# A change to a kernel

A Trainium2 kernel in raw Bass. Each change is traced through the code before it is run; then its result is given, and at the end why.

## The inputs

From the reference program:

~~~python
D_MODEL = 1024
BATCH = 1
SEQ = 1024
DEPTH = 1
DEC_BATCH = 1
DEC_SEQ = 32
PAST_LEN = 2048
CHUNK = 64
Q_BLOCK = 128
EPS = 1e-6
SB_HEADS = 8
SB_DIM = 64
SB_W = SB_HEADS * SB_DIM
MLA_HEADS = 8
MLA_NOPE = 64
MLA_ROPE = 32
MLA_V = 64
Q_RANK = 384
KV_RANK = 256
ROPE_THETA = 10000.0
MLA_W = MLA_HEADS * MLA_V
MIX_W = SB_W + MLA_W
SPLITS = (SB_W, 2 * SB_W, 3 * SB_W, 3 * SB_W + Q_RANK, 3 * SB_W + Q_RANK + KV_RANK)
IN_COLS = 3 * SB_W + Q_RANK + KV_RANK + MLA_ROPE
N_GROUPS = 4
EXP_PER_GROUP = 8
N_EXPERTS = N_GROUPS * EXP_PER_GROUP
TOP_K = 2
D_EXPERT = 256
kernel_name = 'streaming_hybrid_sb_mla_hmoe'
_drawn_inputs = setup_inputs
def setup_inputs(seed: int = 0) -> dict:
    key = jax.random.key(seed)
    ks = iter(jax.random.split(key, 48))
    f32 = jnp.float32
    def nrm(shape, scale=1.0):
        return jax.random.normal(next(ks), shape, f32) * scale
    def gain(n):
        return 1.0 + nrm((DEPTH, n), 0.05)
    D = D_MODEL
    return {
        'x_prompt': nrm((BATCH, SEQ, D)),
        'x_sample': nrm((DEC_BATCH, DEC_SEQ, D)),
        'cache_sb_k': nrm((DEPTH, DEC_BATCH, PAST_LEN, SB_HEADS, SB_DIM)),
        'cache_sb_v': nrm((DEPTH, DEC_BATCH, PAST_LEN, SB_HEADS, SB_DIM)),
        'cache_mla_ckv': nrm((DEPTH, DEC_BATCH, PAST_LEN, KV_RANK)),
        'cache_mla_kpe': nrm((DEPTH, DEC_BATCH, PAST_LEN, MLA_ROPE)),
        'c_prompt': nrm((BATCH, D)),
        'c_sample': nrm((DEC_BATCH, D)),
        'w_ada': nrm((DEPTH, D, 6 * D), 0.5 * D ** -0.5),
        'b_ada': nrm((DEPTH, 6 * D), 0.02),
        'g_mix': gain(D),
        'w_in': nrm((DEPTH, D, IN_COLS), D ** -0.5),
        'g_sb_q': gain(SB_DIM),
        'g_sb_k': gain(SB_DIM),
        'g_qa': gain(Q_RANK),
        'w_qb': nrm((DEPTH, Q_RANK, MLA_HEADS * (MLA_NOPE + MLA_ROPE)), Q_RANK ** -0.5),
        'g_kva': gain(KV_RANK),
        'w_kvb': nrm((DEPTH, KV_RANK, MLA_HEADS * (MLA_NOPE + MLA_V)), KV_RANK ** -0.5),
        'g_mq_nope': gain(MLA_NOPE),
        'g_mk_nope': gain(MLA_NOPE),
        'g_mq_pe': gain(MLA_ROPE),
        'g_mk_pe': gain(MLA_ROPE),
        'w_out': nrm((DEPTH, MIX_W, D), MIX_W ** -0.5),
        'g_ffn': gain(D),
        'w_rg': nrm((DEPTH, D, N_GROUPS), D ** -0.5),
        'b_rg': nrm((DEPTH, N_GROUPS), 0.01),
        'w_re': nrm((DEPTH, D, N_EXPERTS), D ** -0.5),
        'b_re': nrm((DEPTH, N_EXPERTS), 0.01),
        'w_gate': nrm((DEPTH, N_EXPERTS, D, D_EXPERT), D ** -0.5),
        'w_up': nrm((DEPTH, N_EXPERTS, D, D_EXPERT), D ** -0.5),
        'w_down': nrm((DEPTH, N_EXPERTS, D_EXPERT, D), D_EXPERT ** -0.5),
    }
def setup_inputs(seed=0):
    import zlib
    import numpy as np
    out = dict(_drawn_inputs(seed))
    spreads = {}
    factors = {'cache_sb_k': 5.928,
     'cache_mla_ckv': 5.691,
     'cache_mla_kpe': 8.0,
     'g_sb_q': 8.0,
     'g_qa': 8.0,
     'w_qb': 2.675,
     'g_mq_nope': 8.0,
     'g_mk_nope': 8.0,
     'g_mq_pe': 8.0,
     'g_ffn': 3.109,
     'b_rg': 8.0,
     'b_re': 8.0}
    for name, (base, spread) in spreads.items():
        noise = np.random.default_rng([zlib.crc32(name.encode()), seed]).standard_normal(out[name].shape)
        drawn = base * np.exp(spread * noise) if base else spread * noise
        out[name] = __import__('jax').numpy.asarray(drawn.astype(out[name].dtype))
    for name, factor in factors.items():
        out[name] = (out[name] * factor).astype(out[name].dtype)
    return out
~~~

## The kernel

This version passes the check below. Parts that the changes do not touch are left out, as marked.

~~~python
from contextlib import ExitStack
import numpy as np
import concourse.bass as bass
from concourse import mybir
F32 = mybir.dt.float32
BF16 = mybir.dt.bfloat16
U32 = mybir.dt.uint32
I32 = mybir.dt.int32
ALU = mybir.AluOpType
ACT = mybir.ActivationFunctionType
AX = mybir.AxisListType
P = 128
D = 1024
KD = D // P
SEQ, DEC, PAST = 1024, 32, 2048
PT = SEQ // P
NT = PT + 1
# ... lines 18 to 24 left out
SBW = SBH * SBD
# ... lines 26 to 28 left out
NG, EPG, NE, DE = 4, 8, 32, 256
SB_SCALE = SBD ** -0.5
MLA_SCALE = MK ** -0.5
PTILES = PAST // P
SKEYS = PAST + DEC
REGION = 9 * P
PAD = TOK
# ... lines 36 to 41 stand in the diff
               ("g_mk_pe", ROPE), ("g_kva", KR), ("g_qa", QR), ("b_rg", NG), ("b_re", NE)):
    ROWS[_n] = (_at, _at + _w)
# ... lines 44 to 47 left out
class Steps:
    def __init__(self, engine, sem):
        self.engine, self.sem, self.base, self.n, self.total = engine, sem, 0, 0, 0
    def __call__(self, ins):
        ins.then_inc(self.sem, 1)
        self.n += 1
        self.engine.wait_ge(self.sem, self.base + self.n)
# ... lines 55 to 63 left out
class Memory:
    def __init__(self, nc, stack):
        self.nc, self.stack = nc, stack
    def sb(self, name, shape, dt=F32):
        t = self.stack.enter_context(self.nc.sbuf_tensor(name, shape, dt))
        return t
    def ps(self, name, shape, dt=F32):
        return self.stack.enter_context(self.nc.psum_tensor(name, shape, dt))
    def sems(self, names):
        made = [self.nc.alloc_semaphore(n) for n in names.split()]
        USED.extend(made)
        return made
USED = []
def load_queries(nc, g, sp, t):
    b, rows = t % 2, slice(t * P, (t + 1) * P)
# ... lines 79 to 83 left out
def load_keys(nc, g, sp, t):
    b, rows = t % 2, slice(t * P, (t + 1) * P)
# ... lines 86 to 90 left out
def phase_a(nc, io, g):
    with ExitStack() as stack:
        m = Memory(nc, stack)
        COLS, CHUNKS = 2 * D, 4
        KC = KD // CHUNKS
        BLOCKS = COLS // 512
        CT = 512 // P
# ... lines 98 to 103 left out
        late = m.sb("wa_late", [P, 2, KC, COLS])
# ... lines 105 to 119 left out
        def _(sp):
# ... lines 121 to 134 left out
        def _(pool):
# ... lines 136 to 145 left out
            for h in range(MH):
                late = g.hidden[:, h, 0:SEQ].rearrange("p (i c n) -> p i c n", c=2, n=P // 2)[:, :, 1, :]
# ... lines 148 to 153 left out
        def _(act):
# ... lines 155 to 166 left out
        def _(pe):
# ... lines 168 to 197 left out
        def _(dve):
# ... lines 199 to 212 left out
            for name in ("g_mq_nope", "g_mq_pe"):
                part = g.rows[:, slice(*ROWS[name])]
# ... lines 215 to 220 left out
            for j in range(BLOCKS):
                at = j * CT
# ... lines 223 to 231 left out
def phase_b(nc, io, g):
    with ExitStack() as stack:
# ... lines 234 to 253 left out
        TA, TB, X = (m.ps(n, [P, 512]) for n in ("b_TA", "b_TB", "b_X"))
# ... lines 255 to 263 left out
        row = {n: g.rows[:, a:b] for n, (a, b) in ROWS.items()}
# ... lines 265 to 268 left out
        def tiles(engine, body, steps=None):
# ... lines 270 to 285 left out
        def _(sp):
# ... lines 287 to 337 left out
            for t in range(2):
                rows = slice(t * P, (t + 1) * P)
# ... lines 340 to 346 left out
        def _(pe):
# ... lines 348 to 383 left out
            def body(i):
                T, first = width(i), isinstance(i, int) and i == 0
# ... lines 386 to 808 left out
def phase_cd(nc, io, g):
    with ExitStack() as stack:
# ... lines 811 to 814 left out
        small = g.rest[:, PTILES * SBW:]
# ... lines 816 to 837 left out
        BLOCKS, CT = 4, 4
        wa = g.key_region.rearrange("p (b n) -> p b n", b=2)
        S, M = (m.ps(n, [P, 512]) for n in ("c_S", "c_M"))
        wa_in = g.wa_in
        sum_mm, sum_out, mod_mm, mod_done = m.sems("c_sum_mm c_sum_out c_mod_mm c_mod_done")
        A, B, C, DB, E, F = (m.ps(n, [P, 512]) for n in ("c_A", "c_B", "c_C", "c_D", "c_E", "c_F"))
# ... lines 844 to 854 left out
        def tiles(engine, parts, steps=None):
# ... lines 856 to 1253 left out
def phase_e(nc, io, g):
    with ExitStack() as stack:
# ... lines 1256 to 1267 left out
        T = [m.ps(n, [P, 512]) for n in ("e_TA", "e_TB", "e_TC")]
# ... lines 1269 to 1278 left out
        def fills(n):
            t = UNITS[n][0]
            blocks = [(hh, j) for hh in range(2) for j in range(t + 1)]
# ... lines 1282 to 1295 left out
        def _(sp):
# ... lines 1297 to 1308 left out
        def _(pool):
# ... lines 1310 to 1315 left out
            def left(n):
                t, p = UNITS[n]
                for hh in range(2):
                    part = stick[:, n % 2, hh, 0:(t + 1) * P]
                    pool.wait_ge(tanh_done, 2 * n + 1 + hh)
                    nc.gpsimd.tensor_scalar(part, part, -0.5, 0.5, ALU.mult, ALU.add).then_inc(left_done, 1)
            def scale(n):
                t, p = UNITS[n]
                W = (t + 1) * P
                pool.wait_ge(rec_done, n + 1)
                for hh in range(2):
                    part = w[:, hh, weights_at(n):weights_at(n) + W]
# ... lines 1328 to 1346 left out
        def _(pe):
            def sticks(n):
# ... lines 1349 to 1352 left out
                at = scores_at(t, 0)
# ... lines 1354 to 1364 left out
            def latents(n):
                t, p = UNITS[n]
                b, W = t % 2, (t + 1) * P
                at = scores_at(t, 1)
# ... lines 1369 to 1393 left out
            def latents_turned(n):
                for i, blocks in enumerate(fills(n)):
                    at = weights_at(n)
# ... lines 1397 to 1434 left out
        def _(act):
            def tanhs(n):
                t, p = UNITS[n]
                W, at = (t + 1) * P, scores_at(t, 0)
# ... lines 1439 to 1452 left out
            def exponents(n):
                t, p = UNITS[n]
                W, at = (t + 1) * P, scores_at(t, 1)
# ... lines 1456 to 1482 left out
        def _(dve):
# ... lines 1484 to 1491 left out
            def scan(n, hh):
                t, p = UNITS[n]
                back = stick[:, n % 2, hh, 0:(t + 1) * P][:, ::-1]
                least = g.floor[:, SEQ - (t + 1) * P:][:, ::-1]
                dve.wait_ge(left_done, 2 * n + 1 + hh)
                nc.vector.tensor_tensor_scan(back, back, least, 1.0, ALU.mult, ALU.max).then_inc(scan_done, 1)
            def largest(n, hh):
                t, p = UNITS[n]
                at = scores_at(t, 1)
# ... lines 1501 to 1522 left out
def phase_fr(nc, io, g):
    with ExitStack() as stack:
        m = Memory(nc, stack)
        ORDER = [0, PT] + list(range(1, PT))
        GW = 8
# ... lines 1528 to 1540 stand in the diff
        LROWS = NE * REGION // P
        rown = junk[:, 0:LROWS].bitcast(I32)
        rowf = junk[:, LROWS:2 * LROWS]
        pad = m.sb("f_pad", [P, LROWS, 2], U32)
        i32 = m.sb("f_i32", [P, NE], I32)
        idx = m.sb("f_idx", [P, NE])
        first_row = m.sb("f_first_row", [P, NE])
# ... lines 1548 to 1558 left out
        both = m.sb("f_both", [P, 2, NE])
        cum = m.sb("f_cum", [P, NT + 1, NE])
        at = m.sb("f_at", [P, 2])
# ... lines 1562 to 1564 left out
        count = m.sb("f_count", [P, NE])
        cmax = m.sb("f_cmax", [1, 1])
        key = m.sb("f_key", [P, NE])
# ... lines 1568 to 1572 left out
        keyi = m.sb("f_keyi", [1, NE], I32)
        orderf = m.sb("f_orderf", [1, NE])
        second_half = m.sb("f_second_half", [1, NE])
        gsum = m.sb("f_gsum", [P, NG])
# ... lines 1577 to 1582 stand in the diff
        K = m.ps("f_K", [P, 512])
        w_in = g.wo_in
        x_in = m.sems("f_x_in0 f_x_in1")
        st_x2 = m.sems("f_st_x0 f_st_x1")
# ... lines 1587 to 1604 stand in the diff
                   (g.gate_m[:, 0, :], g.modT[:, 40:48, 0]), (g.gate_m[:, 1, :], g.modT[:, 40:48, 1])]
        BANKS = [B, C[1], B, C[1], B, C[1], C[1], B]
        @block.sync
        def _(sp):
            def rows_in(n):
                i, T, side = tile(n)
                if n >= 2:
                    sp.wait_ge(x2_done, n - 1)
                src = io["x_sample"] if side else io["x_prompt"][i * P:(i + 1) * P, :]
                sp.dma_start(xr[0:T, n % 2], src).then_inc(x_in[n % 2], 16)
            rows_in(0)
            rows_in(1)
            sp.dma_start(wr[:, :, 0:NG], io["w_rg"].rearrange("(k p) n -> p k n", p=P)).then_inc(r_in, 16)
            sp.dma_start(wr[:, :, GW:], io["w_re"].rearrange("(k p) n -> p k n", p=P)).then_inc(r_in, 16)
            sp.wait_ge(pad_done, 1)
            sp.dma_start(g.list_dram.rearrange("(p n) o -> p n o", p=P), pad[:]).then_inc(z_out, 16)
            for n in range(NT):
                i, T, side = tile(n)
                sp.wait_ge(x2_done, n + 1)
                sp.dma_start(io["y"][i * P:i * P + T, :], x2[0:T, n % 2]).then_inc(st_x2[n % 2], 16)
# ... lines 1625 to 1627 left out
                sp.dma_start(g.h2_dram[i * P:i * P + T, :], h2[0:T]).then_inc(st_h2, 16)
                if n in (1, 2, 6):
# ... lines 1630 to 1645 stand in the diff
            step(nc.gpsimd.iota(rown, pattern=[[1, LROWS]], base=0, channel_multiplier=LROWS))
            step(nc.gpsimd.iota(i32[:], pattern=[[1, NE]], base=0, channel_multiplier=0))
# ... lines 1648 to 1654 left out
            for n in range(NT):
                i, T, side = tile(n)
                pool.wait_ge(dest_done, n + 1)
                for k in range(2):
                    nc.gpsimd.indirect_dma_start(
                        out=g.list_dram[:, :],
                        out_offset=bass.IndirectOffsetOnAxis(ap=dest[0:T, n % 2, k:k + 1], axis=0),
                        in_=pair[0:T, i, k, :], in_offset=None).then_inc(listed[n % 2], 16)
        @block.tensor
        def _(pe):
            def spread(s):
                _, col = SPREADS[s]
# ... lines 1667 to 1678 left out
            def project(n, c, ks):
                i, T, side = tile(n)
# ... lines 1681 to 1693 left out
            def turned(n):
                i, T, side = tile(n)
                if n == END:
                    pe.wait_ge(h2_half, 1)
# ... lines 1698 to 1704 left out
                for k in range(KD):
                    if n == END and k == KD // 2:
                        end.then_inc(h2T_half_mm, 1)
# ... lines 1708 to 1710 left out
            def routed(n):
                i, T, side = tile(n)
                if n == END:
                    pe.wait_ge(h2T_half, 1)
# ... lines 1715 to 1717 left out
                    pe.wait_ge(lg_done, n)
                else:
# ... lines 1720 to 1725 stand in the diff
                end.then_inc(rt_mm, 1)
# ... lines 1727 to 1739 stand in the diff
            for n in range(NT + 2):
                if n < NT:
                    i, T, side = tile(n)
                    if n >= 2:
                        pe.wait_ge(x2_done, n - 1)
                    if side:
                        pe.wait_ge(row_dve, 4)
                        sample_projected(n).then_inc(pr_mm, 1)
                    else:
# ... lines 1749 to 1751 left out
                        if n == END:
                            end.then_inc(pr_half, 1)
                        if n == 0:
                            spread(2)
# ... lines 1756 to 1761 stand in the diff
                if 1 <= n <= NT:
                    turned(n - 1)
                if n < NT and not side:
                    project(n, 1, range(4, KD)).then_inc(pr_mm, 1)
                    if n == 0:
                        spread(6)
# ... lines 1768 to 1774 stand in the diff
            pe.wait_ge(sorted_done, 1)
            nc.tensor.matmul(R[0:1, 3 * NE:4 * NE], lhsT=own[:], rhs=spot[:], start=True, stop=True).then_inc(rank_mm, 1)
        @block.scalar
        def _(act):
# ... lines 1779 to 1781 left out
            def sample_out():
                act.wait_ge(oT_mm, 1)
                nc.scalar.activation(oT[:], K[:, 0:KD * DEC].rearrange("p (k t) -> p k t", t=DEC), ACT.Copy
                                     ).then_inc(oT_done, 1)
            def h2_out(n):
                i, T, side = tile(n)
                if n == END:
                    act.wait_ge(h2T_half_mm, 1)
                else:
                    act.wait_ge(h2T_mm, n + 1)
                if n:
                    act.wait_ge(rt_mm, n)
# ... lines 1794 to 1817 left out
            def norm(n):
                i, T, side = tile(n)
# ... lines 1820 to 1827 left out
            def exponents(n):
                i, T, side = tile(n)
# ... lines 1830 to 1842 left out
            for n in range(NT + 1):
                if n:
                    h2_out(n - 1)
                if n < END:
                    norm(n)
                elif n == END:
                    norm_halves(n)
                else:
# ... lines 1851 to 1856 stand in the diff
            V = nc.vector
            def spread_out(s):
                dve.wait_ge(row_mm, s + 1)
                V.tensor_copy(SPREADS[s][0], BANKS[s][:]).then_inc(row_dve, 1)
            def constants():
                dve.wait_ge(pool_step, 1)
                step(V.tensor_scalar(rown, rown, P - 1, None, ALU.bitwise_and))
                step(V.tensor_scalar(rowf, rown, float(PAD), None, ALU.add))
                step(V.memset(pad[:].bitcast(F32), 0.0))
                V.tensor_copy(pad[:, :, 0], rowf).then_inc(pad_done, 1)
                dve.wait_ge(pool_step, 4)
# ... lines 1868 to 1872 left out
                step(V.tensor_scalar(first_row[:], idx[:], float(REGION), None, ALU.mult))
                step(V.memset(cum[:, 0, :], 0.0))
                step(V.tensor_copy(cum[0:1, 0, :], first_row[0:1, :]))
                step(V.tensor_scalar(ei[:], pair[0:NE, 0, 0, 0:1].bitcast(I32), EPG - 1, None, ALU.bitwise_and))
                step(V.tensor_scalar(rank[:], ei[:], 0.0, None, ALU.is_equal))
                step(V.tensor_scalar(free[:], ei[:], 0.0, None, ALU.is_gt))
                step(V.tensor_scalar(base[:], pair[0:NE, 0, 0, 0:1], 1.0 / EPG, -float(FIXED), ALU.mult, ALU.add))
# ... lines 1880 to 1889 stand in the diff
                if n == END:
# ... lines 1891 to 1896 stand in the diff
                    return
                dve.wait_ge(pr_mm, n + 1)
                if n >= 2:
                    dve.wait_ge(st_x2[b], 16 * (n // 2))
                if side:
                    for j in range(4):
                        end = V.tensor_copy(x2[0:T, b, j * 256:(j + 1) * 256], C[b][j * DEC:(j + 1) * DEC, 0:256])
# ... lines 1904 to 1908 left out
                V.tensor_tensor(x2[0:T, b], x2[0:T, b], xr[0:T, b], ALU.add).then_inc(x2_done, 1)
            def normed(n):
                i, T, side = tile(n)
# ... lines 1912 to 1914 left out
                if n:
                    dve.wait_ge(h2T_mm, n)
                    dve.wait_ge(st_h2, 16 * n)
                if n == END:
                    for done, cols in ((h2_half, HALVES[0]), (h2_done, HALVES[1])):
                        step(V.scalar_tensor_tensor(h2[:, cols], x2[:, b, cols], st[:, b, 2:3], rows[:, 1, 0, cols],
                                                    ALU.mult, ALU.mult))
                        V.tensor_tensor(h2[:, cols], h2[:, cols], rows[:, 2, 0, cols], ALU.add).then_inc(done, 1)
# ... lines 1923 to 1925 left out
                V.tensor_tensor(h2[0:T], h2[0:T], rows[0:T, 2, side, :], ALU.add).then_inc(h2_done, 1)
            def picked(n):
                i, T, side = tile(n)
# ... lines 1929 to 1932 left out
                V.tensor_tensor(lg[0:T], R[0:T, 0:GW + NE], bias[0:T], ALU.add).then_inc(lg_done, 1)
# ... lines 1934 to 1944 left out
                V.tensor_tensor(top[0:T, b, 1:2], etop[0:T, 1:2], etop[0:T, 0:1], ALU.subtract).then_inc(diff, 1)
# ... lines 1946 to 1951 left out
                V.tensor_tensor(cum[0:T, n + 1, :], cum[0:T, n, :], both[0:T, b], ALU.add).then_inc(both_done, 1)
            def placed(n):
                i, T, side = tile(n)
                b = n % 2
                dve.wait_ge(soft_done, n + 1)
                weight = pair[0:T, i, :, 1].bitcast(F32)
                step(V.tensor_scalar(soft[0:T, b, 2:3], soft[0:T, b, 1:2], 1.0, soft[0:T, b, 0:1],
                                     ALU.add, ALU.mult))
                step(V.reciprocal(weight[:, 0:1], soft[0:T, b, 2:3]))
# ... lines 1961 to 1967 stand in the diff
                V.tensor_copy(dest[0:T, b, :], at[0:T]).then_inc(dest_done, 1)
            spread_out(0)
# ... lines 1970 to 1972 left out
            for n in range(NT + 2):
                if n < NT:
                    residual(n)
# ... lines 1976 to 1998 stand in the diff
            step(V.tensor_scalar(others.rearrange("p (a e) -> p a e", a=NG), groups(key[0:NE])[:, :, 1:], own[:], None,
                                 ALU.is_gt))
            step(V.tensor_reduce(rank[:], others, AX.X, ALU.add))
            step(V.tensor_scalar(rank[:], rank[:], free[:], base[:], ALU.mult, ALU.add))
# ... lines 2003 to 2009 stand in the diff
            step(V.tensor_tensor(orderf[:], orderf[:], g.taken[:], ALU.subtract))
            step(V.tensor_scalar(orderf[:], orderf[:], 0.0, None, ALU.max))
            step(V.tensor_copy(g.over[:], orderf[:]))
            step(V.tensor_reduce(cmax[:], orderf[:], AX.X, ALU.max))
            step(V.tensor_copy(g.longest[:], cmax[:]))
def load_gate_up(nc, io, g, engine, e, b, sem):
    engine.dma_start(g.w_gu[b][:, 0], io["w_gate"][e].rearrange("(p k) n -> p k n", p=P)).then_inc(sem, 16)
# ... lines 2017 to 2044 stand in the diff
        FT = DE // P
        ROWSETS = 4
        blocks = expert_blocks()
        NB = len(blocks)
        wgu, wd = g.w_gu, g.w_down
        SLOTS = len(wgu)
# ... lines 2051 to 2064 stand in the diff
            nth[p] = sum(1 for x in place if place[x] == s)
            place[p], holding[s] = s, p
        li = g.li + [m.sb(f"g_li{b}", [P, 2], U32) for b in range(3, NB)]
        l_li = m.sb("g_l_li", [P, 2], U32)
        xg = g.xg + [g.early[:, 0:D], g.sample_region]
        spare = 2 * KD * DE + 2 * D
        xT = g.first_region[:, spare:spare + 2 * KD * P].rearrange("p (b k t) -> p b k t", b=2, k=KD)
        sig = m.sb("g_sig", [P, DE])
        side = m.sb("g_side", [P, 2])
# ... lines 2074 to 2078 left out
        X = m.ps("g_X", [P, D])
# ... lines 2080 to 2082 left out
        xT_mm, xT_done, gu_mm, sig_done, hid_done, hT_mm, hT_done, dn_mm, y_done, st_y, dve_step, started, l_side = m.sems(
            "g_xT_mm g_xT_done g_gu_mm g_sig_done g_hid_done g_hT_mm g_hT_done g_dn_mm g_y_done g_st_y g_dve_step "
            "g_started l_side")
        wgu_in, wd_in = g.wgu_in, g.wd_in
        li_in = g.li_in + [m.sems(f"g_li_in{b}")[0] for b in range(3, NB)]
        xg_in = m.sems(" ".join(f"g_xg_in{r}" for r in range(ROWSETS)))
        (l_free, l_w, l_ix, l_xg, l_xT_mm, l_xT, l_gu, l_sig, l_hid, l_hT_mm, l_hT, l_dn, l_y, l_st, l_step) = m.sems(
            "l_free l_w l_ix l_xg l_xT_mm l_xT l_gu l_sig l_hid l_hT_mm l_hT l_dn l_y l_st l_step")
        block = stack.enter_context(nc.Block())
        def long_lists(engine, body, with_expert=False):
# ... lines 2093 to 2111 left out
        def gather(r, li, sem):
            nc.gpsimd.indirect_dma_start(out=xg[r][:], out_offset=None, in_=g.h2_dram[:, :],
                                         in_offset=bass.IndirectOffsetOnAxis(ap=li[:, 0:1], axis=0),
                                         bounds_check=TOK - 1, oob_is_err=False).then_inc(sem, 16)
        def transposes(r):
            rows = xg[r][:].rearrange("p (c k) -> p k c", k=KD)
# ... lines 2118 to 2132 left out
        def down(b, slots):
            n = P // len(slots)
            for c in range(2):
                for k in range(FT):
                    for h, s in enumerate(slots):
                        end = nc.tensor.matmul(Y[b][h * n:h * n + n, c * 512:(c + 1) * 512], lhsT=hT[:, b, k, h * n:h * n + n],
                                               rhs=wd[s][:, k, c * 512:(c + 1) * 512], start=k == 0, stop=k == FT - 1,
                                               tile_position=(0, h * n))
            return end
# ... lines 2142 to 2149 stand in the diff
            def expert(r):
                if r not in experts:
# ... lines 2152 to 2170 stand in the diff
            for p in left:
                down_in(p)
            sp.wait_ge(st_y, 16 * NB)
            sp.sem_inc(l_free, 1)
            def long_body(e, row, n):
# ... lines 2176 to 2182 left out
        def _(pool):
            def rows_in(b):
                pool.wait_ge(li_in[b], lists(b))
# ... lines 2186 to 2199 left out
            def long_body(e, row, n):
                pool.wait_ge(l_free, n + 1)
                pool.sem_inc(started, 1)
                nc.gpsimd.dma_start(l_li[:], g.list_dram[bass.ds(e * REGION + row, P), :]).then_inc(l_ix, 16)
# ... lines 2204 to 2208 left out
                scatter(y[:, 0, :], l_li, l_st)
            long_lists(pool, long_body, True)
# ... lines 2211 to 2217 stand in the diff
                    pe.wait_ge(hid_done, b)
                gate_up(b % 2, slots_of(b)).then_inc(gu_mm, 1)
            def rows_turned(b):
                pe.wait_ge(xg_in[b % ROWSETS], 16 * (b // ROWSETS) + 16)
                if b:
# ... lines 2223 to 2229 stand in the diff
                    pe.wait_ge(y_done, b - 1)
                down(b % 2, slots_of(b)).then_inc(dn_mm, 1)
# ... lines 2232 to 2261 left out
        def _(act):
# ... lines 2263 to 2267 left out
            experts = {r: r * EPG for r in range(FIXED)}
            def expert(r):
                if r not in experts:
# ... lines 2271 to 2279 stand in the diff
                list_in(b)
            for b in range(NB):
                act.wait_ge(gu_mm, b + 1)
# ... lines 2283 to 2286 left out
                if b >= 2:
                    act.wait_ge(dn_mm, b - 1)
# ... lines 2289 to 2298 left out
        def _(dve):
# ... lines 2300 to 2363 left out
def program(nc, io):
    USED.clear()
    g = Shared()
    with ExitStack() as stack:
# ... lines 2368 to 2371 left out
        g.list_dram = nc.dram_tensor("list_dram", [NE * REGION, 2], U32, kind="Internal").ap()
        g.qm_dram = nc.dram_tensor("qm_dram", [MH, MK, TOK], F32, kind="Internal").ap()
        g.ident = m.sb("ident", [P, P])
        g.tri = m.sb("tri", [P, P])
        g.ones = m.sb("ones", [P, P])
        g.eps = m.sb("eps", [P, 1])
        g.rows = m.sb("rows", [P, ROWW])
# ... lines 2379 to 2394 left out
        with ExitStack() as keys:
# ... lines 2396 to 2406 left out
            with ExitStack() as weights:
# ... lines 2408 to 2413 left out
                g.x_in, g.xstat, g.xrms, g.xrec, g.xn_done, g.ht_mm = m.sems("x_in xstat xrms xrec xn_done ht_mm")
# ... lines 2415 to 2435 left out
            g.retired = list(USED)
            USED.clear()
            g.oT = mixed.enter_context(nc.sbuf_tensor("oT", [P, PT, KD, P], F32, side="right"))
            phase_e(nc, io, g)
        m = Memory(nc, stack)
        g.gate_m = m.sb("gate_m", [P, 2, D])
# ... lines 2442 to 2447 stand in the diff
        g.w_gu, g.w_down = [], []
        def weight_slot(b):
            g.w_gu.append(m.sb(f"w_gu{b}", [P, 2, KD, DE]))
            g.w_down.append(m.sb(f"w_down{b}", [P, DE // P, D]))
        for b in range(2):
            weight_slot(b)
        turned = g.oT[:].rearrange("p t k n -> p (t k n)")
        for part in (turned, g.first_region[:]):
            g.w_gu.append(part[:, 0:2 * KD * DE].rearrange("p (w k n) -> p w k n", w=2, k=KD))
            g.w_down.append(part[:, 2 * KD * DE:2 * KD * DE + 2 * D].rearrange("p (k n) -> p k n", n=D))
        g.y = turned[:, 6 * KD * P:8 * KD * P].rearrange("p (b n) -> p b n", b=2)
# ... lines 2459 to 2467 stand in the diff
    inv = np.float32(10000.0) ** (-np.arange(0, ROPE, 2, dtype=np.float32) / np.float32(ROPE))
    pos = np.zeros(NT * P, np.float32)
# ... lines 2470 to 2483 left out
    arrays, io = {}, {}
# ... lines 2485 to 2488 left out
        io[name] = nc.dram_tensor(name, a.shape, mybir.dt.from_np(a.dtype), kind="ExternalInput").ap()
# ... lines 2490 to 2495 left out
    for name, shape, _ in outs:
        io[name] = nc.dram_tensor(name, shape, F32, kind="ExternalOutput").ap()
# ... lines 2498 to 2503 left out
~~~

## The check

Each version is built for the chip and then run in the instruction-level simulator with its race detector on. The run must end, and the outputs must be finite and agree with the reference within bounds. A version can fail by a data race, a semaphore race, a deadlock, NaN or inf, wrong values, a read of memory that it has not written, or a refusal by the build. The simulator fills memory that was never written with NaN and refuses most reads of bytes that still belong to an earlier tile.

## Change 1, to the kernel above

~~~diff
--- before.py
+++ after.py
@@ -36,6 +36,7 @@
 FIXED = 4
 RANKS = EPG * 2 - FIXED // 2
 WHOLE, THREE = 1, 9
+EARLY = (FIXED + RANKS - 1, FIXED + 2 * RANKS - 1)
 ROWS = {}
 _at = 0
 for _n, _w in (("g_sb_q", SBD), ("g_sb_k", SBD), ("g_mq_nope", NOPE), ("g_mk_nope", NOPE), ("g_mq_pe", ROPE),
@@ -1528,13 +1529,13 @@
         wo = g.wo
         wr = m.sb("f_wr", [P, KD, GW + NE])
         bias = m.sb("f_bias", [P, GW + NE])
-        rows = m.sb("f_rows", [P, 3, 2, D])
+        rows = g.late[:, 0:6 * D].rearrange("p (a b n) -> p a b n", a=3, b=2)
         o = g.o_s
         oT = m.sb("f_oT", [P, KD, DEC])
-        xr = m.sb("f_xr", [P, 2, D])
-        x2 = m.sb("f_x2", [P, 2, D])
-        h2 = m.sb("f_h2", [P, D])
-        h2T = m.sb("f_h2T", [P, KD, P])
+        xr = g.late[:, 6 * D:8 * D].rearrange("p (b n) -> p b n", b=2)
+        x2 = g.late[:, 8 * D:10 * D].rearrange("p (b n) -> p b n", b=2)
+        h2 = g.late[:, 10 * D:11 * D]
+        h2T = g.late[:, 11 * D:12 * D].rearrange("p (k t) -> p k t", k=KD)
         junk = g.early[:, 0:D]
         st = m.sb("f_st", [P, 2, 4])
         half_st = m.sb("f_half_st", [P, 2])
@@ -1577,6 +1578,13 @@
         gkey = m.sb("f_gkey", [P, NG, NG])
         grank = m.sb("f_grank", [P, NG])
         ei = m.sb("f_ei", [NE, 1], I32)
+        off = m.sb("f_off", [P, NE])
+        small = m.sb("f_small", [P, NG * (EPG - 1)])
+        small_busy = m.sb("f_small_busy", [P, NG * (EPG - 1)])
+        off_busy = m.sb("f_off_busy", [P, NE])
+        low = m.sb("f_low", [P, 2, 8])
+        neg = m.sb("f_neg", [P, 2])
+        lowi = m.sb("f_lowi", [1, 2], I32)
         C = [m.ps(f"f_C{b}", [P, D]) for b in range(2)]
         B = m.ps("f_B", [P, D])
         R = m.ps("f_R", [P, 512])
@@ -1587,18 +1595,22 @@
         listed = m.sems("f_listed0 f_listed1")
         (r_in, z_out, row_mm, row_act, row_dve, oT_mm, oT_done, pr_mm, x2_done, ssq, rms, h2_done,
          h2T_mm, h2T_done, rt_mm, lg_done, diff, soft_done, both_done, rank_mm, dest_done, st_h2, dve_step,
-         pool_step, pad_done, sorted_done, pr_half, x2_half, sq_half, h2_half, h2T_half_mm, h2T_half) = m.sems(
+         pool_step, pad_done, sorted_done, pr_half, x2_half, sq_half, h2_half, h2T_half_mm, h2T_half,
+         early_mm, early_done, order_done) = m.sems(
             "f_r_in f_z_out f_row_mm f_row_act f_row_dve f_oT_mm f_oT_done f_pr_mm f_x2_done f_ssq "
             "f_rms f_h2_done f_h2T_mm f_h2T_done f_rt_mm f_lg_done f_diff f_soft_done f_both_done f_rank_mm "
             "f_dest_done f_st_h2 f_dve_step f_pool_step f_pad_done f_sorted_done "
-            "f_pr_half f_x2_half f_sq_half f_h2_half f_h2T_half_mm f_h2T_half")
+            "f_pr_half f_x2_half f_sq_half f_h2_half f_h2T_half_mm f_h2T_half f_early_mm f_early_done f_order_done")
         END = NT - 1
         HALVES = (slice(0, D // 2), slice(D // 2, D))
-        SIDE = 1 << 16
+        SIDE = 1 << 17
         block = stack.enter_context(nc.Block())
         def tile(n):
             i = ORDER[n]
             return i, DEC if i == PT else P, int(i == PT)
+        def ranks(n):
+            i, T, side = tile(n)
+            return C[(END - 1) % 2][:, 512:512 + NE] if n == END else K[0:T, 0:NE]
         SPREADS = [(rows[:, 0, 0, :], g.modT[:, 16:24, 0]), (rows[:, 1, 0, :], g.scale_m[:, :, 0]),
                    (rows[:, 2, 0, :], g.modT[:, 24:32, 0]), (rows[:, 0, 1, :], g.modT[:, 16:24, 1]),
                    (rows[:, 1, 1, :], g.scale_m[:, :, 1]), (rows[:, 2, 1, :], g.modT[:, 24:32, 1]),
@@ -1630,16 +1642,19 @@
                     q = min(n - 1, 2)
                     load_gate_up(nc, io, g, sp, q * EPG, q, g.wgu_in[q])
                     load_down(nc, io, g, sp, q * EPG, q, g.wd_in[q])
+            sp.wait_ge(early_done, 1)
+            busy, calm = (sp.value_load(g.early_pair[0:1, k:k + 1], min_val=0, max_val=NE - 1) for k in range(2))
+            load_gate_up(nc, io, g, sp, busy, 4, g.wgu_in[4])
+            for b in range(2):
+                sp.wait_ge(st_x2[b], 16 * len(range(b, NT, 2)))
+            load_gate_up(nc, io, g, sp, calm, 5, g.wgu_in[5])
+            load_down(nc, io, g, sp, busy, 4, g.wd_in[4])
+            sp.wait_ge(st_h2, 16 * NT)
+            sp.wait_ge(rt_mm, NT)
+            load_down(nc, io, g, sp, calm, 5, g.wd_in[5])
             sp.wait_ge(pr_mm, NT)
             load_gate_up(nc, io, g, sp, 3 * EPG, 3, g.wgu_in[3])
             load_down(nc, io, g, sp, 3 * EPG, 3, g.wd_in[3])
-            sp.wait_ge(st_h2, 16 * NT)
-            for b in range(2):
-                sp.wait_ge(st_x2[b], 16 * len(range(b, NT, 2)))
-            for b in range(2):
-                sp.wait_ge(listed[b], 32 * len(range(b, NT, 2)))
-            for b in range(3):
-                sp.dma_start(g.li[b][:], list_rows(g, b * EPG * REGION, 0, 1, P)).then_inc(g.li_in[b], 16)
         @block.gpsimd
         def _(pool):
             step = Steps(pool, pool_step)
@@ -1720,6 +1735,7 @@
                     pe.wait_ge(r_in, 32)
                 for k in range(KD):
                     if n == END and k == KD // 2:
+                        ranked(n - 1)
                         pe.wait_ge(h2T_done, n + 1)
                     end = nc.tensor.matmul(R[0:T, 0:GW + NE], lhsT=h2T[:, k, 0:T], rhs=wr[:, k, :],
                                            start=k == 0, stop=k == KD - 1)
@@ -1727,13 +1743,20 @@
             def ranked(n):
                 i, T, side = tile(n)
                 pe.wait_ge(both_done, n + 1)
-                if n:
+                if n == END:
+                    pe.wait_ge(x2_done, n)
+                elif n:
                     pe.wait_ge(dest_done, n)
                 else:
                     pe.wait_ge(oT_done, 1)
-                nc.tensor.matmul(K[0:T, 0:NE], lhsT=g.tri[0:T, 0:T], rhs=both[0:T, n % 2, :], start=True, stop=False)
-                nc.tensor.matmul(K[0:T, 0:NE], lhsT=g.ones[:, 0:T], rhs=cum[:, n, :], start=False, stop=True
+                nc.tensor.matmul(ranks(n), lhsT=g.tri[0:T, 0:T], rhs=both[0:T, n % 2, :], start=True, stop=False)
+                nc.tensor.matmul(ranks(n), lhsT=g.ones[:, 0:T], rhs=cum[:, n, :], start=False, stop=True
                                  ).then_inc(rank_mm, 1)
+            def counted(n):
+                pe.wait_ge(both_done, n)
+                pe.wait_ge(x2_done, n + 1)
+                nc.tensor.matmul(C[n % 2][:, 0:NE], lhsT=g.ones[:], rhs=cum[:, n, :], start=True, stop=True
+                                 ).then_inc(early_mm, 1)
             spread(0)
             spread(1)
             sample_turned()
@@ -1756,6 +1779,8 @@
                             spread(3)
                             pe.wait_ge(w_in[1], 16)
                         project(n, 1, range(4))
+                        if n == END:
+                            counted(n - 1)
                         if n == 0:
                             spread(4)
                             spread(5)
@@ -1768,7 +1793,7 @@
                         spread(7)
                 if 1 <= n <= NT:
                     routed(n - 1)
-                if n >= 2:
+                if n >= 2 and n - 2 != END - 1:
                     ranked(n - 2)
             nc.tensor.matmul(R[:, 2 * NE:3 * NE], lhsT=g.ones[:], rhs=cum[:, NT, :], start=True, stop=True
                              ).then_inc(rank_mm, 1)
@@ -1851,6 +1876,18 @@
                     exponents(END - 1)
                 if n and n != END:
                     exponents(n - 1)
+            ids = {r: r * EPG for r in range(FIXED)}
+            act.wait_ge(early_done, 1)
+            for k, p in enumerate(EARLY):
+                ids[p] = act.value_load(g.early_pair[0:1, k:k + 1], min_val=0, max_val=NE - 1)
+            act.wait_ge(order_done, 1)
+            for b in range(2):
+                act.wait_ge(listed[b], 32 * len(range(b, NT, 2)))
+            for b, pieces in enumerate(expert_blocks()[0:3]):
+                for p, *_ in pieces:
+                    if p not in ids:
+                        ids[p] = act.value_load(g.order[0:1, p:p + 1], min_val=0, max_val=NE - 1)
+                load_list(g, act, pieces, ids, g.li[b], g.li_in[b])
         @block.vector
         def _(dve):
             step = Steps(dve, dve_step)
@@ -1880,10 +1917,40 @@
                 step(V.tensor_scalar(base[:], base[:], rank[:], float(FIXED), ALU.mult, ALU.add))
                 step(V.memset(second_half[:], 0.0))
                 step(V.memset(second_half[:, FIXED:FIXED + RANKS], float(SIDE // NE)))
+                for p, first in zip(EARLY, (SIDE, 0)):
+                    step(V.memset(second_half[:, p:p + 1], float((first - SIDE // 2) // NE)))
+                step(V.tensor_copy(off[:], idx[:]))
+                step(V.tensor_scalar(off_busy[:], idx[:], float(SIDE), None, ALU.add))
                 step(V.memset(g.taken[:], P))
                 for first in (FIXED, FIXED + RANKS):
                     step(V.memset(g.taken[:, first + WHOLE:first + THREE], 3 * P // 4))
                     step(V.memset(g.taken[:, first + THREE:first + RANKS], P // 2))
+            groups = lambda ap: ap.rearrange("p (a e) -> p a e", e=EPG)
+            sorted_in = lambda ap: ap.rearrange("p (a e) -> p a e", a=NG)
+            def sides_and_early_pair():
+                dve.wait_ge(early_mm, 1)
+                step(V.tensor_tensor(count[:], C[(END - 1) % 2][:, 0:NE], first_row[:], ALU.subtract))
+                step(V.tensor_reduce(gsum[:], groups(count[:]), AX.X, ALU.add))
+                step(V.scalar_tensor_tensor(gsum[:], gsum[:], float(NG), idx[:, 0:NG], ALU.mult, ALU.add))
+                step(V.tensor_tensor(gkey[:], gsum[:].unsqueeze(1).broadcast_to([P, NG, NG]),
+                                     gsum[:].unsqueeze(2).broadcast_to([P, NG, NG]), ALU.is_gt))
+                step(V.tensor_reduce(grank[:], gkey[:], AX.X, ALU.add))
+                step(V.scalar_tensor_tensor(grank[:], grank[:], -float(NG - 1), grank[:], ALU.add, ALU.mult))
+                for k, (o, ranked_by, sign) in enumerate(((off_busy, small_busy, 1.0), (off, small, -1.0))):
+                    offs = groups(o[:])[:, :, 1:]
+                    step(V.scalar_tensor_tensor(offs, grank[:].unsqueeze(2).broadcast_to([P, NG, EPG - 1]), sign * SIDE / 2.0,
+                                                offs, ALU.mult, ALU.add))
+                    step(V.scalar_tensor_tensor(sorted_in(ranked_by[:]), groups(count[:])[:, :, 1:], -float(NE), offs,
+                                                ALU.mult, ALU.subtract))
+                    step(V.max(low[:, k, :], ranked_by[:]))
+                step(V.tensor_scalar(neg[:], low[:, :, 0], -1.0, None, ALU.mult))
+                step(V.tensor_copy(lowi[:], neg[0:1]))
+                V.tensor_scalar(g.early_pair[:], lowi[:], NE - 1, None, ALU.bitwise_and).then_inc(early_done, 1)
+            def early_pair_last():
+                step(V.tensor_scalar(small[:], small[:], low[:, 1, 0:1], None, ALU.is_ge))
+                step(V.scalar_tensor_tensor(small[:], small_busy[:], low[:, 0, 0:1], small[:], ALU.is_ge, ALU.add))
+                offs = groups(off[:])[:, :, 1:]
+                step(V.scalar_tensor_tensor(offs, sorted_in(small[:]), -SIDE / 2.0, offs, ALU.mult, ALU.add))
             def residual(n):
                 i, T, side = tile(n)
                 b = n % 2
@@ -1891,6 +1958,8 @@
                     dve.wait_ge(st_x2[b], 16 * (n // 2))
                     dve.wait_ge(x_in[b], 16 * (n // 2) + 16)
                     for sem, value, done, cols in ((pr_half, 1, x2_half, HALVES[0]), (pr_mm, n + 1, x2_done, HALVES[1])):
+                        if sem is pr_mm:
+                            sides_and_early_pair()
                         dve.wait_ge(sem, value)
                         step(V.tensor_tensor(x2[:, b, cols], C[b][:, cols], rows[:, 0, 0, cols], ALU.mult))
                         V.tensor_tensor(x2[:, b, cols], x2[:, b, cols], xr[:, b, cols], ALU.add).then_inc(done, 1)
@@ -1961,7 +2030,7 @@
                 step(V.tensor_tensor(weight[:, 1:2], weight[:, 0:1], soft[0:T, b, 1:2], ALU.mult))
                 dve.wait_ge(rank_mm, n + 1)
                 step(V.tensor_tensor(pick[0:T, b], pick[0:T, b],
-                                     K[0:T, 0:NE].unsqueeze(1).broadcast_to([T, 2, NE]), ALU.mult))
+                                     ranks(n).unsqueeze(1).broadcast_to([T, 2, NE]), ALU.mult))
                 step(V.tensor_reduce(at[0:T], pick[0:T, b], AX.X, ALU.add))
                 if n >= 2:
                     dve.wait_ge(listed[b], 32 * (n // 2))
@@ -1976,23 +2045,16 @@
                     if n >= 2:
                         placed(n - 2)
                     normed(n)
+                if n == NT:
+                    early_pair_last()
+                    placed(n - 2)
                 if 1 <= n <= NT:
                     picked(n - 1)
-                if n >= NT:
+                if n > NT:
                     placed(n - 2)
             dve.wait_ge(rank_mm, NT + 1)
             step(V.tensor_tensor(count[:], R[:, 2 * NE:3 * NE], first_row[:], ALU.subtract))
-            groups = lambda ap: ap.rearrange("p (a e) -> p a e", e=EPG)
-            step(V.tensor_reduce(gsum[:], groups(count[:]), AX.X, ALU.add))
-            step(V.scalar_tensor_tensor(gsum[:], gsum[:], float(NG), idx[:, 0:NG], ALU.mult, ALU.add))
-            step(V.tensor_tensor(gkey[:], gsum[:].unsqueeze(1).broadcast_to([P, NG, NG]),
-                                 gsum[:].unsqueeze(2).broadcast_to([P, NG, NG]), ALU.is_gt))
-            step(V.tensor_reduce(grank[:], gkey[:], AX.X, ALU.add))
-            step(V.scalar_tensor_tensor(grank[:], grank[:], -float(NG - 1), grank[:], ALU.add, ALU.mult))
-            step(V.scalar_tensor_tensor(key[:], count[:], float(NE), idx[:], ALU.mult, ALU.add))
-            sortable = groups(key[:])[:, :, 1:]
-            step(V.scalar_tensor_tensor(sortable, grank[:].unsqueeze(2).broadcast_to([P, NG, EPG - 1]), -SIDE / 2.0, sortable,
-                                        ALU.mult, ALU.add))
+            step(V.scalar_tensor_tensor(key[:], count[:], float(NE), off[:], ALU.mult, ALU.add))
             step(V.tensor_tensor(eq[0:NE], key[0:NE], g.ident[0:NE, 0:NE], ALU.mult))
             step(V.tensor_reduce(own[:], eq[0:NE], AX.X, ALU.add))
             others = eq[0:NE, 0:NE - FIXED]
@@ -2003,7 +2065,8 @@
             V.tensor_scalar(spot[:], idx[0:NE], rank[:], None, ALU.is_equal).then_inc(sorted_done, 1)
             dve.wait_ge(rank_mm, NT + 2)
             step(V.tensor_copy(keyi[:], R[0:1, 3 * NE:4 * NE]))
-            step(V.tensor_scalar(g.order[:], keyi[:], NE - 1, None, ALU.bitwise_and))
+            V.tensor_scalar(g.order[:], keyi[:], NE - 1, None, ALU.bitwise_and).then_inc(order_done, 1)
+            dve.wait_ge(order_done, 1)
             step(V.tensor_copy(orderf[:], g.order[:]))
             step(V.tensor_tensor(orderf[:], R[0:1, 3 * NE:4 * NE], orderf[:], ALU.subtract))
             step(V.scalar_tensor_tensor(orderf[:], orderf[:], 1.0 / NE, second_half[:], ALU.mult, ALU.subtract))
@@ -2017,28 +2080,28 @@
     engine.dma_start(g.w_gu[b][:, 1], io["w_up"][e].rearrange("(p k) n -> p k n", p=P)).then_inc(sem, 16)
 def load_down(nc, io, g, engine, e, b, sem):
     engine.dma_start(g.w_down[b][:], io["w_down"][e].rearrange("(p k) n -> p k n", p=P)).then_inc(sem, 16)
-def list_rows(g, row, first, step, n):
-    rows = g.list_dram[bass.ds(row, n * step), :].rearrange("(r q s) c -> s q r c", r=8, s=step)
-    return rows[first]
+def load_list(g, engine, pieces, ids, li, sem):
+    for p, row, n, at in pieces:
+        engine.dma_start(li[at:at + n, :], g.list_dram[bass.ds(ids[p] * REGION + row, n), :]).then_inc(sem, 16)
 def expert_blocks():
     busy = lambda r: FIXED + r
     calm = lambda r: FIXED + RANKS + r
     def whole(p):
-        return [(p, 0, 1, P, 0)]
+        return [(p, 0, P, 0)]
     def halves(p, q):
-        return [(p, 0, 1, P // 2, 0), (q, 0, 1, P // 2, P // 2)]
+        return [(p, 0, P // 2, 0), (q, 0, P // 2, P // 2)]
     def four_in_three(three, shared):
         w = 3 * P // 4
-        return [[(p, 0, 1, w, 0), (shared, i, 3, DEC, w)] for i, p in enumerate(three)]
+        return [[(p, 0, w, 0), (shared, i * DEC, DEC, w)] for i, p in enumerate(three)]
     single = [whole(p) for p in (busy(0), calm(0))]
-    paired = [halves(busy(r), calm(r)) for r in range(THREE, RANKS)]
+    paired = [halves(*EARLY)] + [halves(busy(r), calm(r)) for r in range(THREE, RANKS - 1)]
     fours = []
     for r in range(WHOLE, THREE, 4):
         fours.append(four_in_three([busy(r), busy(r + 1), busy(r + 2)], calm(r + 3)))
         fours.append(four_in_three([calm(r), calm(r + 1), calm(r + 2)], busy(r + 3)))
     fixed = [whole(p) for p in range(FIXED)]
-    blocks = fixed[0:3] + paired[0:1] + fixed[3:4] + fours[0] + fours[1] + paired[1:2] + single[0:1] + paired[2:3]
-    return blocks + single[1:2] + paired[3:4] + fours[2] + fours[3] + paired[4:5]
+    blocks = paired[0:1] + fixed[0:1] + paired[1:2] + fixed[1:2] + fours[0] + fours[1] + fixed[2:3] + paired[2:3] + fixed[3:4]
+    return blocks + paired[3:4] + fours[2] + single[0:1] + fours[3] + single[1:2] + paired[4:5]
 def phase_g(nc, io, g):
     with ExitStack() as stack:
         m = Memory(nc, stack)
@@ -2051,14 +2114,15 @@
         order = []
         first_block, last_block = {}, {}
         for b in range(NB):
-            for p, *_ in blocks[b]:
+            for p, _, _, _ in blocks[b]:
                 if p not in first_block:
                     order.append(p)
                     first_block[p] = b
                 last_block[p] = b
         place, nth, instead = {}, {}, {}
         holding = {}
-        order = list(range(FIXED)) + [p for p in order if p >= FIXED]
+        known = list(range(FIXED)) + list(EARLY)
+        order = known + [p for p in order if p not in known]
         for q, p in enumerate(order):
             s = q if q < SLOTS else min(holding, key=lambda x: last_block[holding[x]])
             instead[p] = last_block[holding[s]] if q >= SLOTS else None
@@ -2142,8 +2206,8 @@
         def lists(b):
             return 16 * len(blocks[b])
         def slots_of(b):
-            unit = min(n for _, _, _, n, _ in blocks[b])
-            return [place[p] for p, _, _, n, _ in blocks[b] for _ in range(n // unit)]
+            unit = min(n for _, _, n, _ in blocks[b])
+            return [place[p] for p, _, n, _ in blocks[b] for _ in range(n // unit)]
         @block.sync
         def _(sp):
             experts = {r: r * EPG for r in range(FIXED)}
@@ -2152,19 +2216,14 @@
                     experts[r] = sp.value_load(g.order[0:1, r:r + 1], min_val=0, max_val=NE - 1)
                 return experts[r]
             def gate_up_in(p):
-                if instead[p] is not None:
-                    sp.wait_ge(gu_mm, instead[p] + 1)
+                sp.wait_ge(gu_mm, instead[p] + 1)
                 load_gate_up(nc, io, g, sp, expert(p), place[p], wgu_in[place[p]])
             def down_in(p):
-                if instead[p] is not None:
-                    sp.wait_ge(dn_mm, instead[p] + 1)
+                sp.wait_ge(dn_mm, instead[p] + 1)
                 load_down(nc, io, g, sp, expert(p), place[p], wd_in[place[p]])
-            def freed(p):
-                return -2 if instead[p] is None else instead[p]
-            sp.wait_ge(xg_in[0], 16)
             left = []
-            for p in order[FIXED:]:
-                while left and freed(left[0]) + 2 <= freed(p):
+            for p in order[len(known):]:
+                while left and instead[left[0]] + 2 <= instead[p]:
                     down_in(left.pop(0))
                 gate_up_in(p)
                 left.append(p)
@@ -2211,7 +2270,7 @@
         @block.tensor
         def _(pe):
             def first_products(b):
-                for p, *_ in blocks[b]:
+                for p, _, _, _ in blocks[b]:
                     pe.wait_ge(wgu_in[place[p]], 32 * nth[p] + 32)
                 pe.wait_ge(xT_done, b + 1)
                 if b:
@@ -2223,7 +2282,7 @@
                     pe.wait_ge(xT_done, b)
                 transposes(b % ROWSETS).then_inc(xT_mm, 1)
             def second_products(b):
-                for p, *_ in blocks[b]:
+                for p, _, _, _ in blocks[b]:
                     pe.wait_ge(wd_in[place[p]], 16 * nth[p] + 16)
                 pe.wait_ge(hT_done, b + 1)
                 if b >= 2:
@@ -2271,9 +2330,7 @@
                     experts[r] = act.value_load(g.order[0:1, r:r + 1], min_val=0, max_val=NE - 1)
                 return experts[r]
             def list_in(b):
-                for r, first, step, n, at in blocks[b]:
-                    act.dma_start(li[b][at:at + n, :], list_rows(g, expert(r) * REGION, first, step, n)
-                                  ).then_inc(li_in[b], 16)
+                load_list(g, act, blocks[b], {p: expert(p) for p, *_ in blocks[b]}, li[b], li_in[b])
             nc.scalar.activation(table[:], g.eps[0:1], ACT.Sigmoid)
             act.wait_ge(xg_in[0], 16)
             for b in range(3, AHEAD):
@@ -2442,6 +2499,7 @@
         g.over = m.sb("over", [1, NE], I32)
         g.taken = m.sb("taken", [1, NE], I32)
         g.order = m.sb("order", [1, NE], I32)
+        g.early_pair = m.sb("early_pair", [1, 2], I32)
         g.longest = m.sb("longest", [1, 1], I32)
         g.wgu_in = m.sems("wgu_in0 wgu_in1 wgu_in2 wgu_in3 wgu_in4 wgu_in5")
         g.wd_in = m.sems("wd_in0 wd_in1 wd_in2 wd_in3 wd_in4 wd_in5")
@@ -2459,9 +2517,11 @@
         g.xg = [m.sb(f"g_xg{r}", [P, D]) for r in range(2)]
         g.li = [m.sb(f"g_li{b}", [P, 2], U32) for b in range(3)]
         g.li_in = m.sems("g_li_in0 g_li_in1 g_li_in2")
+        g.late = m.sb("late", [P, 12 * D])
+        for part in (g.late[:, 0:6 * D], g.late[:, 6 * D:]):
+            g.w_gu.append(part[:, 0:2 * KD * DE].rearrange("p (w k n) -> p w k n", w=2, k=KD))
+            g.w_down.append(part[:, 2 * KD * DE:].rearrange("p (k n) -> p k n", n=D))
         phase_fr(nc, io, g)
-        for b in range(FIXED, 6):
-            weight_slot(b)
         phase_g(nc, io, g)
         mixed.close()
 def rope_table():
~~~

### Trace

1. The hunks, in order.
- `EARLY = (17, 31)`, since FIXED=4 and RANKS=14.
- `rows`, `xr`, `x2`, `h2`, `h2T` become views of `g.late` at 0:6D, 6D:8D, 8D:10D, 10D:11D, 11D:12D.
- New tiles `off`, `small`, `small_busy`, `off_busy`, `low`, `neg`, `lowi`; new semaphores `early_mm`, `early_done`, `order_done`; SIDE is 1<<17; `ranks(n)`.
- SP loads slots 4 and 5 inside phase_fr and no longer loads the lists.
- PE: `ranked(7)` moves into `routed(8)`; `ranked(8)` goes to C[1][:,512:544]; `counted(7)` goes to C[1][:,0:32].
- ACT loads lists 0 to 2. DVE picks sides and the early pair; `placed(7)` moves before `picked(8)`.
- `load_list` has contiguous pieces of four fields; block order and `known` change; SP in phase_g drops its `xg_in[0]` wait.
- `g.early_pair` and `g.late` are added; the late `weight_slot` calls go.

2. Does SP overwrite live bytes? The append order makes w_gu[4] = late 0:4D (rows[0] and rows[1]), w_down[4] = late 4D:6D (rows[2]), w_gu[5] = late 6D:10D (xr, x2), w_down[5] = late 10D:12D (h2, h2T). `early_done` fires between the two halves of `residual(8)`, before `rows[:, 0, 0, cols]` is read for the second half and before `normed(8)` reads rows[1] and rows[2]. By that semaphore alone this would be a race. However, SP reaches the load only after its loop, whose last trip has `sp.wait_ge(x2_done, n + 1)` = 9 and then issues the store of `h2`. That store must follow `h2_done`; its own wait is in left-out lines 1625 to 1627. The last h2 addition is itself the last row read, and the pre-change h2 store needed the same wait. With it, rows, xr and DVE's x2 reads are finished. ACT's squares of x2 feed the statistic used for h2, so they precede it too.

3. The other overwrites: slot 5 gate/up waits `st_x2` at 80 and 64, so the y stores have read x2. Down slot 5 waits `st_h2` 144 and `rt_mm` 9. The last `routed` reads h2T, and PE's h2 reads in `turned(8)` precede it; PE matmuls complete in program order. The xr loads were waited through `x_in`. Nothing live is left in `late`.

4. Deadlock around `counted(7)`? PE at n=8 issues pr_half, `project(8,1,range(4))`, then waits both_done 7 (`picked(6)`, DVE trip 7) and x2_done 8 (`residual(7)`). Both precede DVE's `residual(8)`. DVE does the first half, waits early_mm 1, then waits pr_mm 9, which PE issues after `turned(7)`; that needs h2_done 8 from trip 7. The wait chain goes forward.

5. Trips 9 and 10. PE trip 8 ends with `ranked(6)` (rank_mm 7), and DVE's `placed(6)` follows. Trip 9: `routed(8)` issues half its matmuls, then `ranked(7)`, needing both_done 8 (`picked(7)`, DVE trip 8) and dest_done 7 (`placed(6)`, trip 8). DVE trip 9 runs `placed(7)`, needing rank_mm 8 and soft_done 8. ACT produces the latter by `exponents(7)` after `h2_out(8)`, which depends on normed and turned, not on `placed(7)`. Then `picked(8)` waits rt_mm 9. In trip 10 `ranked(8)` makes rank_mm 9, and the final counts are 10 and 11 as DVE awaits. No cycle appears.

6. PSUM. `ranked(7)` sits inside an open group in R but writes K, another bank. `counted(7)` and `ranked(8)` write C[1]'s two banks after x2_done 8, which is DVE's last read of tile 7; the open projection is in C[0]. The PSUM page says groups share bits only within a bank and quadrant, so no bits cross. DVE reads C[1]'s first bank after early_mm, and PE does not write that bank again. Each DVE instruction has one PSUM tensor.

7. Buffer reuse under the new DVE order: `placed(7)` uses parity 1, `picked(8)` writes parity 0, and `placed(6)` has finished with parity 0. `both[0]` was read by `ranked(6)`, awaited through rank_mm 7. Safe.

8. The arithmetic. `(grank-3)*grank` is 0,-2,-2,0. For busy, offs = idx+SIDE+grank*SIDE/2: idx for middle groups, idx+SIDE for the others. `ranked_by` = -(32·count)-offs, so V.max of 28 elements gives the least middle key. For calm, off = idx (outer) or idx+SIDE (middle), and the maximum selects the least outer key. `neg` & 31 yields the expert.

9. `early_pair_last` marks just those two, since idx makes keys unique, and subtracts 65536. Keys: count ≤ 1056 gives at most 33823. Busy ≥ 131072; early busy lies in 65536 to 99359; ordinary calm ≤ 33823; early calm is negative. Hence the positions are 17 and 31, matching EARLY. `second_half` there is +2048 and -2048, so orderf restores the count; the bitwise and of a negative multiple of 32 plus idx is idx. All values are below 2^18 and exact in fp32. `small`, `off` and `low` are written before use.

10. Does an early choice from seven tiles lose tokens? `g.taken` at 17 and 31 is P//2, the halves block takes 64, and `over` covers the rest by the long lists. Pieces now read rows 0:96 as three runs of 32, equal to taken 96.

11. ACT lists: early_done, order_done, then listed 160 and 128 (32 times 5 and 4). Block 0 needs 17 and 31 from `early_pair`, block 1 the constant, block 2 positions 13 and 27 from `g.order`, written before order_done. li_in totals 32, 16, 32 equal `lists(b)`. The DMA page makes only the full count meaningful, and these waits are full totals.

12. Slots. known = 0..3, 17, 31 take places 0..5, as loaded. Blocks total 23. Replacement by hand: block 2's pair takes slots 4 and 5 after block 0; fours[0] takes slots freed after 1, 2, 2, 3 (first use 4); fours[1] after 4, 5, 6, 6 (use 7 to 9); block 11 after 7, 8; fours[2] after 10, 11, 11, 12. Every `instead` precedes first use and is never None, so the unconditional waits are sound. A deferred down load has instead ≥ instead[p]-1, so its first use is no earlier than block instead[p]; gate/up cannot wait on it.

13. Removed `xg_in[0]` wait: every SP load now waits gu_mm ≥ 1 instead. Space: 12D of views replaces equal tiles in phase_fr and equal slots in phase_g; the additions are about 560 bytes per partition. Outside the long lists, register loads stay at 28 on SP and ACT.

14. Weighing: no fault was found. The riskiest new access is the load of slot 4 over `rows`, closed by SP's program order behind the last `h2` store, whose wait is unseen but required by that store. The version is expected to pass.

Verdict before the run: it passes the check (chance of passing: 85 in 100).

### Result

The version passed the check. It also gave the right result on a Trainium2 chip.

## Why change 1 passed

A near version failed with a data race:

~~~text
PsumBankConflict: PSUM bank conflict (core 0): PE WRITE(f_R) and the earlier DVE READ(f_R) both use PSUM bank 6, partitions 0-31, and nothing orders them: the earlier instruction is DVE instruction #1039 and engine PE is only synchronized with DVE instructions through #1036.
Prior Instruction I-7911 : DVE TensorTensor wait:S[f_early_mm]>=1 out=[dt.float32@f_count_set:[[32, 128], [1, 32]]] in=[dt.float32@f_R_set+128:[[512, 128], [1, 32]], dt.float32@f_first_row_set:[[32, 128], [1, 32]]] op=AluOpType.subtract  update:S[f_dve_step]++1
[cut]
~~~

From that version to this one (the hunks that bear on the fault; 10 others are left out):

~~~diff
--- before.py
+++ after.py
@@ -1750,5 +1755,6 @@
             def counted(n):
                 pe.wait_ge(both_done, n)
-                nc.tensor.matmul(R[:, 4 * NE:5 * NE], lhsT=g.ones[:], rhs=cum[:, n, :], start=True, stop=True
+                pe.wait_ge(x2_done, n + 1)
+                nc.tensor.matmul(C[n % 2][:, 0:NE], lhsT=g.ones[:], rhs=cum[:, n, :], start=True, stop=True
                                  ).then_inc(early_mm, 1)
             spread(0)
@@ -1923,6 +1930,5 @@
             def sides_and_early_pair():
                 dve.wait_ge(early_mm, 1)
-                offs = groups(off[:])[:, :, 1:]
-                step(V.tensor_tensor(count[:], R[:, 4 * NE:5 * NE], first_row[:], ALU.subtract))
+                step(V.tensor_tensor(count[:], C[(END - 1) % 2][:, 0:NE], first_row[:], ALU.subtract))
                 step(V.tensor_reduce(gsum[:], groups(count[:]), AX.X, ALU.add))
                 step(V.scalar_tensor_tensor(gsum[:], gsum[:], float(NG), idx[:, 0:NG], ALU.mult, ALU.add))
~~~

The near version broke at the PSUM home of the early counts, which DVE reads while PE continues with other work. The near version wrote them with `nc.tensor.matmul(R[:, 4 * NE:5 * NE], ...)`. DVE read them as `f_R_set+128`, in instruction #1039.

The next PE write to R is likely `routed(7)` in the same trip, since the message as printed does not name that matmul. Its waits do not cover the count read. PE was synchronized only through #1036, likely `picked(6)`'s `both_done`; the two instructions of `residual(8)`'s first half then fit before #1039. `routed` writes columns 0 to 39 and the read takes 128 to 159. Disjoint columns do not help: the PSUM page keeps engines apart by bank × quadrant, and the message reports bank 6, partitions 0-31.

The passing line is `nc.tensor.matmul(C[n % 2][:, 0:NE], ...)` with n = 7. `pe.wait_ge(x2_done, n + 1)` places it after DVE's last read of tile 7's projection in C[1], and `early_mm` orders the DVE read after it. Tile 8 projects into C[0]. `ranked(8)` uses C[1] from column 512, the other 2 KiB bank. No later PE write in `phase_fr` reaches the counts' bank.

The trace in hindsight. Step 6 decided it: "DVE reads C[1]'s first bank after early_mm, and PE does not write that bank again", which is exactly what the near version lacked in R. Step 4 gives the `x2_done` 8 wait that opens that bank.

Recounts agree: key limit 33823, early busy 65536 to 99359, 23 blocks, slot releases 1, 2, 2, 3, and list totals 32, 16, 32.

Step 2 rested on the unseen `h2_done` wait before the last h2 store. Step 5 rested partly on the unseen waits of `exponents` and on the left-out rest of `h2_out`, step 12 on PE's unseen loop order. The passing run settles these for the checker, and the chip run gave the right result. Step 14 ranked the slot 4 load above the PSUM move.

To carry over. When a change adds a matmul whose result another engine reads while PE works on, find PE's next write to that whole PSUM bank, whatever its columns, and check that a wait orders it after the read.
